# A change to a kernel

A Trainium2 kernel in raw Bass. Each change is traced through the code before it is run; then its result is given, and at the end why.

## The inputs

From the reference program:

~~~python
D_MODEL = 1024
BATCH = 1
SEQ = 256
DEPTH = 1
N_META = 16
NORM_EPS = 1e-5
GLA_HEADS = 4
GLA_KEY = D_MODEL // 2
GLA_VAL = D_MODEL
GLA_DK = GLA_KEY // GLA_HEADS
GLA_DV = GLA_VAL // GLA_HEADS
GLA_GATE_RANK = 16
GLA_GATE_NORM = 16.0
GLA_CHUNK = 64
RWKV_HEAD = 64
RWKV_WIDTH = D_MODEL
RWKV_HEADS = RWKV_WIDTH // RWKV_HEAD
RWKV_DECAY_RANK = 64
RWKV_A_RANK = 64
RWKV_GATE_RANK = 160
RWKV_GN_EPS = 64e-5
N_EXPERTS = 32
TOP_K = 4
D_EXPERT = D_MODEL
SWIGLU_LIMIT = 7.0
SWIGLU_ALPHA = 1.702
IN_SPLITS = (GLA_KEY, GLA_KEY, GLA_VAL, GLA_VAL, GLA_GATE_RANK,
             RWKV_WIDTH, RWKV_WIDTH, RWKV_WIDTH, RWKV_DECAY_RANK, RWKV_A_RANK, RWKV_GATE_RANK,
             D_MODEL, D_MODEL)
D_IN = sum(IN_SPLITS)
kernel_name = 'hybrid_gla_rwkv7_moe_block'
~~~

The reference program's inputs, by name, type and shape:

~~~text
x: float32 [1, 256, 1024]
meta_tokens: float32 [16, 1024]
norm_mix_g: float32 [1, 1024]
w_in: float32 [1, 1024, 8496]
w_gla_a2: float32 [1, 16, 512]
b_gla_a: float32 [1, 512]
gla_norm_g: float32 [1, 256]
w_gla_o: float32 [1, 1024, 1024]
mu_r: float32 [1, 1024]
mu_k: float32 [1, 1024]
mu_v: float32 [1, 1024]
mu_w: float32 [1, 64]
mu_a: float32 [1, 64]
mu_g: float32 [1, 160]
w_decay2: float32 [1, 64, 1024]
b_decay: float32 [1, 1024]
w_a2: float32 [1, 64, 1024]
b_a: float32 [1, 1024]
w_gate2: float32 [1, 160, 1024]
k_k: float32 [1, 1024]
k_a: float32 [1, 1024]
r_k: float32 [1, 16, 64]
ln_x_g: float32 [1, 1024]
ln_x_b: float32 [1, 1024]
w_rwkv_o: float32 [1, 1024, 1024]
w_out: float32 [1, 1024, 1024]
norm_ffn_g: float32 [1, 1024]
w_router: float32 [1, 1024, 32]
b_router: float32 [1, 32]
w_exp_gu: float32 [1, 32, 1024, 2048]
b_exp_gu: float32 [1, 32, 2048]
w_exp_down: float32 [1, 32, 1024, 1024]
b_exp_down: float32 [1, 32, 1024]
norm_final_g: float32 [1024]
~~~

## The kernel

This version passes the check below. Parts that the changes do not touch are left out, as marked.

~~~python
import concourse.bass as bass
from concourse import mybir
from contextlib import ExitStack
import numpy as np
P = 128
D = 1024
SEQ = 256
N_META = 16
T = SEQ + N_META
KC = D // P
CHUNK = 64
PAD = -N_META % CHUNK
NCHUNK = (T + PAD) // CHUNK
TP = NCHUNK * CHUNK
GH, GDK, GDV = 4, 128, 256
HEAD = 64
NORM_EPS = 1e-5
RWKV_GN_EPS = 64e-5
GATE_NORM = 16.0
DECAY_SCALE = float(np.exp(-0.5))
NE = 32
TOPK = 4
FE = 1024
LIMIT = 7.0
ALPHA = 1.702
SLOTS = 64
BLOCKS = SEQ // SLOTS
ITEMS = NE + SEQ * TOPK // SLOTS + 1
PIECE = 4096
RING = 6
TILE = 32
LEVELS = 5
PARAMS = {}
# ... lines 34 to 39 left out
NPARAM = _at
MU = PARAMS["mu_r"]
CONSTS = {}
# ... lines 43 to 47 left out
NCONST = _at
MOE_CONSTS = {}
# ... lines 50 to 53 left out
NMOE_CONST = _at
def constants():
# ... lines 56 to 66 left out
    slots = np.tile(np.arange(SLOTS)[None, :], (P, 2))
# ... lines 68 to 71 left out
def block_kernel(nc, A):
    f32, i32, u32 = mybir.dt.float32, mybir.dt.int32, mybir.dt.uint32
    ALU, ACT, AX = mybir.AluOpType, mybir.ActivationFunctionType, mybir.AxisListType
    ds = bass.ds
    with ExitStack() as ctx:
        ctx.enter_context(nc.allow_non_contiguous_dma("rows of a piece"))
        FLOATS = 53000
        arena = ctx.enter_context(nc.sbuf_tensor("arena", [P, FLOATS], f32))
        ps = ctx.enter_context(nc.psum_tensor("ps", [P, 8 * 512], f32))
        sems = {}
        def sem(name):
            if name not in sems:
                sems[name] = ctx.enter_context(nc.semaphore(name))
            return sems[name]
        def at(off, *shape):
            n = int(np.prod(shape))
            assert off + n <= FLOATS
            v = arena[:, off:off + n]
            if len(shape) == 2:
                v = v.rearrange("p (a b) -> p a b", a=shape[0])
            elif len(shape) == 3:
                v = v.rearrange("p (a b c) -> p a b c", a=shape[0], b=shape[1])
            return v
        def bank(b, *shape):
            n = int(np.prod(shape))
            v = ps[:, 512 * b:512 * b + n]
            if len(shape) == 2:
                v = v.rearrange("p (a b) -> p a b", a=shape[0])
            elif len(shape) == 3:
                v = v.rearrange("p (a b c) -> p a b c", a=shape[0], b=shape[1])
            return v
        used = [0]
        def take(n):
            used[0] += n
            return used[0] - n
# ... lines 107 to 121 left out
        def late(n):
            if isinstance(n, int) and n == NCHUNK:
                return at(o_late + 4 * SEQ // CHUNK * TP, 4 * SEQ // CHUNK, CHUNK)
            return late_rows[:, :, ds(CHUNK * n, CHUNK)]
        def in_rows(x):
            return x.rearrange("p u (b t) -> p u b t", t=CHUNK)
        def by_unit(n):
            return late(n).rearrange("p (u b) t -> p u b t", u=4)
        par = at(o_par, NPARAM)
        om = at(o_om, NPARAM - MU)
        def pcol(name, m=0, n=P):
            return par[0:n, PARAMS[name] + m:PARAMS[name] + m + 1]
        def omcol(name, m=0, n=P):
            c = PARAMS[name] - MU + m
            return om[0:n, c:c + 1]
        def const(name, n):
            return at(o_const + CONSTS[name], n)
        ident, ones, half_ones = const("ident", P), const("ones", P), const("half_ones", P)
# ... lines 140 to 146 left out
        def piece(j, n, w):
            return at(ring[j], n, w)
# ... lines 149 to 151 left out
        GA = slice(32, 48)
# ... lines 153 to 175 left out
        g_ffn = at(o_u, D)
        mused = [o_gv]
        def mtake(n):
            mused[0] += n
            assert mused[0] <= o_gv + 5 * KC * TP
            return mused[0] - n
# ... lines 182 to 184 left out
        b_dn = at(mtake(D), D)
        assert mused[0] <= o_ra
        mused[0] = o_ra
        u2 = at(mtake(2 * D), 2, D)
        b_gu = at(mtake(2 * FE), 2 * FE)
        assert mused[0] <= o_rr
        acc = at(mtake(2 * D), 2, D)
        g_fin = at(mtake(D), D)
        before = at(o_mc + MOE_CONSTS["before"], P)
        slot_ids = at(o_mc + MOE_CONSTS["slot_ids"], BLOCKS * 2 * SLOTS)
        row_id = at(o_mc + MOE_CONSTS["row_id"], 1)
        ids = at(o_mc + MOE_CONSTS["ids"], P)
        logits, chosen, comb, pos = (at(mtake(2 * NE), 2, NE) for _ in range(4))
        rs2 = at(mtake(2), 2)
# ... lines 199 to 201 left out
        probs, negmax, psums = at(mtake(8), 2, 4), at(mtake(2), 2), at(mtake(2), 2)
        one_hot, weighted = (at(mtake(2 * TOPK * NE), 2, TOPK, NE) for _ in range(2))
# ... lines 204 to 211 left out
        combT = at(mtake(2 * P), 2, P)
        sel = at(mtake(SLOTS), SLOTS)
        gat = at(mtake(2 * SLOTS), 2, SLOTS)
        scat = at(mtake(4 * SLOTS), 2, 2 * SLOTS)
        lused = [o_late]
        def ltake(n):
            lused[0] += n
            assert lused[0] <= o_late + 3 * KC * SEQ
            return lused[0] - n
        scatT = at(ltake(2 * P), 2, P)
        xg = at(ltake(512), 512)
        xT = at(ltake(512), 4, 2, SLOTS)
        h_gate, h_sig, h_up = (at(ltake(512), 512) for _ in range(3))
        actT = at(ltake(512), 4, 2, SLOTS)
        ye = at(ltake(512), 512)
# ... lines 227 to 229 left out
            def __init__(self, eng, name):
                self.eng, self.sem, self.base, self.n = eng, sem(name), 0, 0
            def done(self, ins):
                ins.then_inc(self.sem, 1)
                self.n += 1
            def wait(self):
                self.eng.wait_ge(self.sem, self.base + self.n)
            def link(self, ins):
                self.done(ins)
                self.wait()
            def enter(self, i, per):
                self.start, self.n, self.per = self.n, 0, per
                self.base = self.start + i * per
            def leave(self, trips):
                assert self.n == self.per, (self.n, self.per)
                self.base, self.n = 0, self.start + trips * self.per
        PRODUCTS = {"h_sumsq": 1, "small_projected": 2, "lora_projected": 8, "gate_projected": 4, "g_sumsq": 1, "y_sum": 1, "y_sumsq": 1, "bonus_sum": 1, "out_gate": 1, "logits": 1, "h2_sumsq": 1, "h2_turned": 2, "counted": 1, "items_spread": 1, "comb_turned": 1, "dn_bias": 1}
        def product(name, n=1):
            names = list(PRODUCTS)
            return sum(PRODUCTS[x] for x in names[:names.index(name)]) + n
        def credit(eng, *names):
            for name in names:
                eng.sem_inc(sem(name), 1)
        def after(eng, name, n):
            eng.wait_ge(sem(name), n + 1)
        def apart(eng, name):
            eng.sem_inc(sem(name), 1)
        block = ctx.enter_context(nc.Block())
        A_ = A
        @block.sync
        def _(sp):
# ... lines 261 to 275 left out
            with sp.Fori(1, KC // 2) as i:
                for odd, j, first in ((0, 0, 1), (1, 3, 0)):
                    sp.wait_ge(sem(f"slot{j}_free"), first + i)
                    sp.dma_start(piece(j, KC, 384), A_["w_rwkv"][ds(2 * i + odd, 1)].rearrange("a p k n -> (a p) k n")
                                 ).then_inc(sem(f"slot{j}"), 16)
# ... lines 281 to 290 left out
            FREE = {0: 8, 1: 5, 2: 5, 3: 7, 4: 0, 5: 0}
            def first_load(j):
                if FREE[j]:
                    sp.wait_ge(sem(f"slot{j}_free"), FREE[j])
                if j < 4:
                    src = A_["w_gu"][0, 256 * j:256 * j + 256, :].rearrange("(k p) n -> p k n", p=P)
                    sp.dma_start(piece(j, 2, 2048), src).then_inc(sem(f"slot{j}"), 16)
                else:
                    src = A_["w_dn"][0, 512 * (j - 4):512 * (j - 4) + 512, :].rearrange("(k p) n -> p k n", p=P)
                    sp.dma_start(piece(j, 4, 1024), src).then_inc(sem(f"slot{j}"), 16)
# ... lines 301 to 309 left out
            sp.wait_ge(sem("items_ready"), 1)
# ... lines 311 to 326 left out
        def _(pe):
            mm, tr = nc.tensor.matmul, nc.tensor.transpose
            credit(pe, "act_turned")
            def project(dst, lhs, rhs):
                for k in range(KC):
                    last = mm(dst, lhs(k), rhs(k), start=(k == 0), stop=(k == KC - 1))
                return last
            pe.wait_ge(sem("params_loaded"), 32)
            pe.wait_ge(sem("h_squared"), 1)
            project(bank(0, T), lambda k: ones, lambda k: rv_sq[:, k, :]).then_inc(sem("product"), 1)
# ... lines 337 to 341 left out
            last.then_inc(sem("product"), 1)
            project(bank(2, T), lambda k: small[:, k, 128:256], lambda k: uT[:, k, :]).then_inc(sem("product"), 1)
# ... lines 344 to 352 left out
                   ).then_inc(sem("product"), 1)
# ... lines 354 to 357 left out
                   ).then_inc(sem("product"), 1)
# ... lines 359 to 402 left out
            def fill(u):
                late_half(NCHUNK, 2, 2, 2 * u)
                late_half(NCHUNK, 2, 2, 2 * u + 1)
            def chunk_products(n, sn, c, sc, piece_at=None):
                prep, turn = n is not None, c is not None
                def since(name, k):
                    if not (isinstance(k, int) and k == 0):
                        pe.wait_ge(sem(name), k)
                def turned(b, src):
                    for m, h in pairs:
                        last = mm(bank(b, KC, CHUNK)[h, m, :], src[h, m, :], half_ident[h, :], start=True, stop=True)
                    last.then_inc(sem("turned"), 1)
                def level(l, second):
                    if second:
                        pe.wait_ge(sem("prod_ready"), LEVELS * n + l)
                    else:
                        pe.wait_ge(sem("inv_ready"), LEVELS * n + l)
                    apart(pe, "pe_passed")
                    for m, q in tiles:
                        if second:
                            last = mm(bank(5, KC, TILE)[q, m, :], prod[q, m, :], tileT[q, m, :], start=True, stop=True)
                        else:
                            last = mm(bank(4, KC, TILE)[q, m, :], low_at[q, l - 1, m, :], tile[q, m, :], start=True, stop=True)
                    last.then_inc(sem("step_product" if second else "level_product"), 1)
# ... lines 427 to 444 left out
                    last.then_inc(sem("product"), 1)
# ... lines 446 to 564 left out
            def by_head(src, name):
                for m in range(KC):
                    last = mm(bank(4, KC, SEQ)[:, m, :], half_ones, src[:, m, :], start=True, stop=True)
                last.then_inc(sem("product"), 1)
            def out_unit(odd, u, b0, src):
                w = piece(3 * odd, KC, 512)
                return project(bank(b0, 4, SEQ)[:, u, :], lambda k: w[:, k, P * u:P * u + P], lambda k: src[:, k, real])
# ... lines 572 to 595 left out
            last.then_inc(sem("product"), 1)
# ... lines 597 to 606 left out
                    logits_.then_inc(sem("product"), 1)
# ... lines 608 to 613 left out
                    squares.then_inc(sem("product"), 1)
            for n, (src, ready) in ((1, (ra, "r_branch")), (2, (rr, "mixed"))):
                pe.wait_ge(sem(ready), 1)
                for odd, j, first in ((0, 0, 6), (1, 3, 5)):
                    pe.wait_ge(sem(f"slot{j}"), 16 * (first + n))
                    for u in range(4):
                        last = out_unit(odd, u, (0, 4, 0)[n] + 2 * odd, src)
# ... lines 621 to 628 left out
                last.then_inc(sem("product"), 1)
# ... lines 630 to 633 left out
            mm(bank(4, 3, NE)[:, 2, :], ones, chosen[:, 0, :], start=True, stop=False)
            mm(bank(4, 3, NE)[:, 2, :], ones, chosen[:, 1, :], start=False, stop=True).then_inc(sem("product"), 1)
            def gather(n):
                pe.wait_ge(sem("gather_ready"), n)
                for blk in range(2):
                    for half in range(2):
                        last = mm(bank(2, 512)[64 * half:64 * half + 64, :], gat[:, blk, :],
                                  u2[:, blk, 512 * half:512 * half + 512], start=(blk == 0), stop=(blk == 1))
                last.then_inc(sem("gathered"), 1)
            def turn_x(n):
                pe.wait_ge(sem("xg_ready"), n)
                for q in range(4):
                    last = tr(bank(3, 4, P)[:, q, :], xg[:, P * q:P * q + P], ident)
                last.then_inc(sem("x_turned"), 1)
            def scatter():
                for blk in range(2):
                    for half in range(2):
                        h = slice(64 * half, 64 * half + 64)
                        last = mm(bank(4 + 2 * blk + half, 512), scatT[h, blk, :], ye[h, :], start=True, stop=True)
                last.then_inc(sem("scattered"), 1)
            pe.wait_ge(sem("u2_ready"), 2)
            pe.wait_ge(sem("h2_kept"), 2)
            gather(1)
            turn_x(1)
            pe.wait_ge(sem("extra_items"), 1)
            mm(bank(0, 2, P)[:, 0, :], bc_e, ident, start=True, stop=True)
            mm(bank(0, 2, P)[:, 1, :], bc_b, ident, start=True, stop=True).then_inc(sem("product"), 1)
            pe.wait_ge(sem("comb_ready"), 1)
            for blk in range(2):
                last = tr(bank(1, 2, P)[0:NE, blk, :], comb[:, blk, :], ident)
            last.then_inc(sem("product"), 1)
            pe.wait_ge(sem("combT_ready"), 1)
            pe.wait_ge(sem("moe_loaded"), 48)
            for blk in range(2):
                for half in range(2):
                    last = mm(bank(4 + 2 * blk + half, 512), combT[0:NE, blk, :], b_dn[0:NE, 512 * half:512 * half + 512],
                              start=True, stop=True)
            last.then_inc(sem("product"), 1)
            pe.wait_ge(sem("loop_buffers"), 1)
            n_items = pe.value_load(nitems.bitcast(i32)[0:1, 0:1], min_val=NE, max_val=ITEMS)
            with pe.Fori(0, n_items) as w:
                pe.wait_ge(sem("x_ready"), w + 1)
                pe.wait_ge(sem("select_ready"), w + 1)
                after(pe, "act_ready", w)
                for b in range(2):
                    for half in range(2):
                        mm(bank(b, 512)[64 * half:64 * half + 64, :], sel, b_gu[:, FE * b + 512 * half:FE * b + 512 * half + 512],
                           start=True, stop=False)
                for k in range(KC):
                    j, first = k // 2, (8, 5, 5, 7)[k // 2]
                    if k % 2 == 0:
                        pe.wait_ge(sem(f"slot{j}"), 16 * w + 16 * (first + 1))
                    wk = piece(j, 2, 2048)
                    for b in range(2):
                        for half in range(2):
                            last = mm(bank(b, 512)[64 * half:64 * half + 64, :], xT[:, k % 4, k // 4, :],
                                      wk[:, k % 2, FE * b + 512 * half:FE * b + 512 * half + 512],
                                      start=False, stop=(k == KC - 1))
                    if k % 2:
                        last.then_inc(sem(f"slot{j}_free"), 1)
                after(pe, "ye_ready", w)
                after(pe, "scatT_ready", w)
                after(pe, "acc_added", w)
                scatter()
                gather(w + 2)
                turn_x(w + 2)
                after(pe, "acc_added", w + 1)
                for blk in range(2):
                    last = tr(bank(4, 2, P)[:, blk, :], scat[:, blk, :], ident)
                last.then_inc(sem("scat_turned"), 1)
                after(pe, "act_ready", w + 1)
# ... lines 705 to 716 left out
                                  wk[:, k % 4, 512 * half:512 * half + 512], start=(k == 0), stop=(k == KC - 1))
                    if k % 4 == 3:
                        last.then_inc(sem(f"slot{j}_free"), 1)
            after(pe, "ye_ready", n_items)
            after(pe, "scatT_ready", n_items)
            after(pe, "acc_added", n_items)
            scatter()
        @block.scalar
        def _(act):
            own = Own(act, "act_own")
# ... lines 727 to 731 left out
            f(eps[:, 3:4], eps[:, 0:1], ACT.Sqrt)
            act.wait_ge(sem("product"), product("h_sumsq", 1))
            f(rs1, bank(0, T), ACT.Sqrt, scale=1.0 / D, bias=eps[:, 0:1]).then_inc(sem("h_std"), 1)
            act.wait_ge(sem("one_minus"), 1)
            smalls = ((waT, 128, "mu_wa", 0), (sg[:, 0, :], 128, "mu_g", 0), (sg[:, 1, :], 32, "mu_g", 1))
            for n, (dst, rows, mu, m) in enumerate(smalls):
                if n < 2:
                    act.wait_ge(sem("product"), product("small_projected", n + 1))
                else:
                    act.wait_ge(sem("slot0_free"), 1)
                f(dst[0:rows, :], bank(1 + n, T)[0:rows, :], ACT.Copy, scale=omcol(mu, m, rows)).then_inc(sem("small_part"), 1)
                if n == 0:
                    act.wait_ge(sem("small_evacuated"), 1)
                    f(waT[0:64, :], waT[0:64, :], ACT.Tanh).then_inc(sem("wa_ready"), 1)
            f(gaT[GA, :], bank(3, T)[GA, :], ACT.Copy).then_inc(sem("ga_ready"), 1)
            act.wait_ge(sem("small_evacuated"), 3)
            own.done(f(sg[:, 0, :], sg[:, 0, :], ACT.Sigmoid))
            own.done(f(sg[0:32, 1, :], sg[0:32, 1, :], ACT.Sigmoid))
            act.wait_ge(sem("pads_cleared"), 1)
            for m in range(KC):
                act.wait_ge(sem("product"), product("lora_projected", m + 1))
                b = 4 + 2 * (m % 2)
                f(ra[:, m, PAD:], bank(b, T), ACT.Sigmoid, bias=pcol("b_decay", m)).then_inc(sem("lora_evacuated"), 1)
                f(rb[:, m, PAD:], bank(b + 1, T), ACT.Sigmoid, bias=pcol("b_a", m)).then_inc(sem("lora_evacuated"), 1)
            for h in range(GH):
                act.wait_ge(sem("product"), product("gate_projected", h + 1))
                f(g_abs[:, h, :], bank(h, T), ACT.Abs, bias=pcol("b_gla_a", h)).then_inc(sem("gate_read"), 1)
            act.wait_ge(sem("gate_read"), GH)
# ... lines 760 to 804 left out
                def copy(dst, src, needed, k, ready):
                    act.wait_ge(sem(needed), k)
                    apart(act, "act_passed")
                    f(dst, src, ACT.Copy).then_inc(sem(ready), 1)
                def keep_late(n, b):
                    f(late(n)[:, 8 * b:8 * b + 8, :], bank(b, 8, CHUNK), ACT.Copy).then_inc(sem("late_evacuated"), 1)
# ... lines 811 to 825 left out
                    act.wait_ge(sem("product"), product("g_sumsq", 1))
# ... lines 827 to 864 left out
            act.wait_ge(sem("slot2_free"), 5)
            f(late(NCHUNK)[:, 8:16, :], bank(1, 8, CHUNK), ACT.Copy).then_inc(sem("late_evacuated"), 1)
            act.wait_ge(sem("state_ready"), NCHUNK)
            act.dma_start(w_gate2[:, 0, :], A_["w_gate2"][0:128, :]).then_inc(sem("gate2_loaded"), 16)
# ... lines 869 to 873 left out
            f(late(3), late(3), ACT.Sigmoid).then_inc(sem("gates_ready"), 1)
            act.wait_ge(sem("product"), product("y_sumsq", 1))
            f(rk[:, :, real], bank(4, KC, SEQ), ACT.Sqrt, scale=1.0 / HEAD, bias=eps[:, 1:2]).then_inc(sem("y_std"), 1)
            act.dma_start(hT[:, :, :], A_["hT"]).then_inc(sem("h_loaded"), 16)
            f(late(4), late(4), ACT.Sigmoid)
# ... lines 879 to 884 left out
            act.dma_start(w_r[:, :, :], A_["w_router"]).then_inc(sem("router_loaded"), 16)
            act.dma_start(b_r, A_["b_router"].broadcast_to((P, NE))).then_inc(sem("router_loaded"), 16)
            act.dma_start(at(o_mc, NMOE_CONST), A_["moe_consts"]).then_inc(sem("router_loaded"), 16)
            act.dma_start(b_dn[0:NE, :], A_["b_dn"]).then_inc(sem("moe_loaded"), 16)
            act.wait_ge(sem("slot2_free"), 5)
            act.dma_start(g_ffn, A_["norm_ffn_g"].broadcast_to((P, D))).then_inc(sem("g_ffn_loaded"), 16)
            act.wait_ge(sem("b_gu_cleared"), 1)
            act.dma_start(b_gu[0:NE, :], A_["b_gu"]).then_inc(sem("moe_loaded"), 16)
            for half in range(2):
                us = slice(4 * half, 4 * half + 4)
                act.wait_ge(sem("h2_ready"), half + 1)
                f(rv[:, us, real], h2T[:, us, :], ACT.Square).then_inc(sem("h2_squared"), 1)
            act.wait_ge(sem("product"), product("h2_sumsq", 1))
            f(rs2, bank(6, 2, 512)[:, :, 0:1].rearrange("p a b -> p (a b)"), ACT.Sqrt, scale=1.0 / D, bias=eps[:, 0:1]
              ).then_inc(sem("h2_std"), 1)
            act.wait_ge(sem("product"), product("h2_sumsq", 1))
            act.dma_start(g_fin[:, :], A_["norm_final_g"].broadcast_to((P, D))).then_inc(sem("moe_loaded"), 16)
            act.wait_ge(sem("h2_rstd"), 1)
            for blk in range(2):
                act.wait_ge(sem("product"), product("h2_turned", blk + 1))
                f(u2[:, blk, :], bank(2 * blk, D), ACT.Copy, scale=rs2[:, blk:blk + 1]).then_inc(sem("u2_scaled"), 1)
            for blk in range(2):
                f(acc[:, blk, :], bank(2 * blk, D), ACT.Copy).then_inc(sem("h2_kept"), 1)
            act.wait_ge(sem("top_ready"), 1)
            for blk in range(2):
# ... lines 910 to 912 left out
                ins.then_inc(sem("probs_ready"), 1)
            def keep_x(n):
                act.wait_ge(sem("gathered"), n)
                f(xg, bank(2, 512), ACT.Copy).then_inc(sem("xg_ready"), 1)
                act.wait_ge(sem("x_turned"), n)
                f(xT.rearrange("p a b c -> p (a b c)"), bank(3, 512), ACT.Copy).then_inc(sem("x_ready"), 1)
            keep_x(1)
            act.wait_ge(sem("product"), product("comb_turned", 1))
            f(combT[0:NE, :, :], bank(1, 2, P)[0:NE, :, :], ACT.Copy).then_inc(sem("combT_ready"), 1)
            act.wait_ge(sem("items_ready"), 1)
            n_items = act.value_load(nitems.bitcast(i32)[0:1, 0:1], min_val=NE, max_val=ITEMS)
            with act.Fori(0, n_items) as w:
                act.wait_ge(sem("gate_clamped"), w + 1)
                f(h_sig, h_gate, ACT.Sigmoid, scale=ALPHA).then_inc(sem("gate_sigmoid"), 1)
                keep_x(w + 2)
                act.wait_ge(sem("scat_turned"), w + 1)
                f(scatT.rearrange("p a b -> p (a b)"), bank(4, 2 * P), ACT.Copy).then_inc(sem("scatT_ready"), 1)
                after(act, "act_turned", w + 1)
                f(actT.rearrange("p a b c -> p (a b c)"), bank(2, 512), ACT.Copy).then_inc(sem("actT_ready"), 1)
                act.wait_ge(sem("slot5_free"), w + 1)
                f(ye, bank(3, 512), ACT.Copy).then_inc(sem("ye_ready"), 1)
            after(act, "acc_added", n_items + 1)
            for blk in range(2):
                own.done(f(fin[:, blk, :], acc[:, blk, :], ACT.Square, accum_out=fss[:, blk:blk + 1]))
            own.wait()
            f(frs, fss, ACT.Sqrt, scale=1.0 / D, bias=eps[:, 0:1]).then_inc(sem("final_std"), 1)
        @block.vector
        def _(dve):
            v = nc.vector
            own = Own(dve, "dve_own")
            link, done = own.link, own.done
            credit(dve, "gla_qk_evacuated", "rkv_evacuated", "act_ready")
            done(v.memset(eps[:, 0:1], NORM_EPS))
            done(v.memset(eps[:, 1:2], RWKV_GN_EPS))
            own.wait()
# ... lines 948 to 974 left out
            def chunks_of(x, n):
                return x.rearrange("p n (c t) -> p (n c) t", t=CHUNK)
            def spread(x, n):
                return chunks_of(x, n)[:, :, CHUNK // 2 - 1:CHUNK // 2].broadcast_to((P, n * NCHUNK, CHUNK))
            def boundary(dst, x, n):
                by = x.rearrange("p n (c t) -> p n c t", t=CHUNK)
                link(v.tensor_tensor(dst.rearrange("p n (c o) -> p n c o", o=1), by[:, :, :, CHUNK - 1:CHUNK],
                                     by[:, :, :, CHUNK // 2 - 1:CHUNK // 2], ALU.subtract))
                link(v.tensor_tensor(dst[:, :, 0:NCHUNK - 1].rearrange("p n (c o) -> p n c o", o=1),
                                     dst[:, :, 0:NCHUNK - 1].rearrange("p n (c o) -> p n c o", o=1),
                                     by[:, :, 1:, CHUNK // 2 - 1:CHUNK // 2], ALU.add))
# ... lines 986 to 1008 left out
                    v.tensor_tensor(k, bank(4 * odd + 1, T), k, ALU.mult).then_inc(sem("gla_qk_evacuated"), 1)
# ... lines 1010 to 1042 left out
                    v.scalar_tensor_tensor(row(ra), row(ra), -1.0, rn, ALU.mult, ALU.mult).then_inc(sem("rkv_evacuated"), 1)
# ... lines 1044 to 1052 left out
            def over_units(x):
                return x.broadcast_to((P, KC, TILE))
# ... lines 1055 to 1096 left out
            def double(n, l):
                dve.wait_ge(sem("step_product"), LEVELS * n + l)
                link(v.tensor_tensor(tileT, bank(5, KC, TILE), tileT, ALU.add))
                v.transpose(tile.rearrange("p a b -> p (a b)"), tileT.rearrange("p a b -> p (a b)")
                            ).then_inc(sem("inv_ready"), 1)
# ... lines 1102 to 1131 left out
            dve.wait_ge(sem("product"), product("y_sum", 1))
# ... lines 1133 to 1138 left out
            dve.wait_ge(sem("product"), product("bonus_sum", 1))
# ... lines 1140 to 1143 left out
            dve.wait_ge(sem("product"), product("out_gate", 1))
# ... lines 1145 to 1161 left out
            g_cols = par[:, PARAMS["norm_ffn_g"]:PARAMS["norm_ffn_g"] + KC].rearrange("p (k n) -> p k n", n=1)
            v.tensor_tensor(w_r, w_r, g_cols.broadcast_to((P, KC, NE)), ALU.mult).then_inc(sem("w_r_scaled"), 1)
            dve.wait_ge(sem("h_loaded"), 32)
            for odd, j, first in ((0, 0, 8), (1, 3, 7)):
                us = slice(4 * odd, 4 * odd + 4)
                dve.wait_ge(sem(f"slot{j}_free"), first)
                v.tensor_tensor(h2T[:, us, :], bank(2 * odd, 4, SEQ), h2T[:, us, :], ALU.add).then_inc(sem("h2_ready"), 1)
            for x in (h_up, h_gate, scatT, ye, item_b[:, 0:NE]):
                done(v.memset(x, 0.0))
            done(v.tensor_copy(item_e[:, 0:NE], ids[:, 0:NE]))
            dve.wait_ge(sem("h2_std"), 1)
            v.reciprocal(rs2, rs2).then_inc(sem("h2_rstd"), 1)
            dve.wait_ge(sem("h2_rstd"), 1)
            dve.wait_ge(sem("product"), product("logits", 1))
            for blk in range(2):
                done(v.scalar_tensor_tensor(logits[:, blk, :], bank(4 + blk, NE), rs2[:, blk:blk + 1], b_r, ALU.mult, ALU.add))
# ... lines 1178 to 1193 left out
            link(v.tensor_tensor(weighted[:, :, 0:2, :], one_hot[:, :, 0:2, :], one_hot[:, :, 2:4, :], ALU.add))
            v.tensor_tensor(chosen.rearrange("p a (b e) -> p a b e", b=1), weighted[:, :, 0:1, :], weighted[:, :, 1:2, :],
                            ALU.add).then_inc(sem("chosen_ready"), 1)
            dve.wait_ge(sem("chosen_ready"), 1)
            dve.wait_ge(sem("product"), product("counted", 1))
            link(v.scalar_tensor_tensor(pos, bank(4, 3, NE)[:, 0:2, :], 1.0, chosen, ALU.add, ALU.mult))
            done(v.tensor_scalar(pos, pos, -1.0, None, ALU.add))
            link(v.tensor_copy(count, bank(4, 3, NE)[:, 2, :]))
            for blk in range(2):
                ins = v.tensor_scalar(gat[:, blk, :], slot_ids[:, 0:SLOTS], pos[:, blk, 0:1], None, ALU.is_equal)
                if blk == 0:
                    done(ins)
            ins.then_inc(sem("gather_ready"), 1)
            link(v.tensor_scalar(extra, count, float(SLOTS), None, ALU.is_gt))
            for b in range(2, BLOCKS):
# ... lines 1209 to 1218 left out
            link(v.tensor_scalar(bc_e, ones, item_eb[:, 0:1], None, ALU.mult))
            v.tensor_scalar(bc_b, ones, item_eb[:, 1:2], None, ALU.mult).then_inc(sem("extra_items"), 1)
            link(v.tensor_scalar(nitems[:, 1:2], ends[:, NE - 1:NE], float(NE), None, ALU.add))
            done(v.tensor_copy(nitems.bitcast(i32)[:, 0:1], nitems[:, 1:2]))
            dve.wait_ge(sem("product"), product("items_spread", 1))
            done(v.tensor_copy(item_e[:, NE:], bank(0, 2, P)[:, 0, :]))
            link(v.tensor_scalar(item_b[:, NE:], bank(0, 2, P)[:, 1, :], float(2 * SLOTS), None, ALU.mult))
            link(v.tensor_copy(item_ei.bitcast(i32), item_e))
            v.tensor_copy(item_bi.bitcast(i32), item_b).then_inc(sem("items_ready"), 1)
            dve.wait_ge(sem("probs_ready"), 2)
            link(v.reciprocal(psums, psums))
            for blk in range(2):
                done(v.tensor_scalar(probs[:, blk, :], probs[:, blk, :], psums[:, blk:blk + 1], None, ALU.mult))
# ... lines 1232 to 1237 left out
            v.tensor_tensor(comb.rearrange("p a (b e) -> p a b e", b=1), one_hot[:, :, 0:1, :], one_hot[:, :, 1:2, :],
                            ALU.add).then_inc(sem("comb_ready"), 1)
            dve.wait_ge(sem("comb_ready"), 1)
            dve.wait_ge(sem("items_ready"), 1)
            def item(w):
                e = dve.value_load(item_ei.bitcast(i32)[0:1, ds(w, 1)], min_val=0, max_val=NE - 1)
                first = dve.value_load(item_bi.bitcast(i32)[0:1, ds(w, 1)], min_val=0, max_val=(BLOCKS - 1) * 2 * SLOTS)
                return e, first
            def select_tokens(e, first):
                for blk in range(2):
                    ins = v.tensor_scalar(gat[:, blk, :], slot_ids[:, ds(first, SLOTS)], pos[:, blk, ds(e, 1)], None,
                                          ALU.is_equal)
                ins.then_inc(sem("gather_ready"), 1)
            def select_results(w, e, first):
                for blk in range(2):
                    v.tensor_scalar(scat[:, blk, :], slot_ids[:, ds(first, 2 * SLOTS)], pos[:, blk, ds(e, 1)],
                                    comb[:, blk, ds(e, 1)], ALU.is_equal, ALU.mult)
                v.tensor_scalar(sel, row_id[:, 0:1].broadcast_to((P, SLOTS)), item_e[:, ds(w, 1)], None, ALU.is_equal
                                ).then_inc(sem("select_ready"), 1)
            e, first = item(0)
            select_results(0, e, first)
            v.memset(h_sig[:, 0:1], 0.0).then_inc(sem("loop_buffers"), 1)
            dve.wait_ge(sem("product"), product("dn_bias", 1))
            dve.wait_ge(sem("h2_kept"), 2)
            v.tensor_tensor(acc.rearrange("p a d -> p (a d)"), bank(4, 2 * D), acc.rearrange("p a d -> p (a d)"), ALU.add
                            ).then_inc(sem("acc_added"), 1)
            dve.wait_ge(sem("acc_added"), 1)
            n_items = dve.value_load(nitems.bitcast(i32)[0:1, 0:1], min_val=NE, max_val=ITEMS)
            def add_scattered(n):
                dve.wait_ge(sem("scattered"), n)
                for q in range(4):
                    part = acc.rearrange("p a (h d) -> p (a h) d", h=2)[:, q, :]
                    ins = v.tensor_tensor(part, bank(4 + q, 512), part, ALU.add)
                ins.then_inc(sem("acc_added"), 1)
            with dve.Fori(0, n_items) as w:
                own.enter(w, 2)
# ... lines 1274 to 1283 left out
                after(dve, "gate_sigmoid", w + 1)
                v.tensor_tensor(h_up, h_up, h_sig, ALU.mult).then_inc(sem("act_ready"), 1)
                add_scattered(w + 1)
                dve.wait_ge(sem("scat_turned"), w + 1)
                select_results(w + 1, e, first)
            own.leave(0)
            add_scattered(n_items + 1)
            dve.wait_ge(sem("final_std"), 1)
# ... lines 1292 to 1297 left out
        def _(pool):
            g = nc.gpsimd
            pool.wait_ge(sem("factors_done"), 1)
            def chunk_extras(n):
                cols = ds(CHUNK * n, CHUNK)
                if not isinstance(n, int):
                    pool.wait_ge(sem("g_increment"), n)
                g.tensor_copy(g_v, gv[:, :, cols])
                g.tensor_copy(g_k, gk[:, :, cols])
                g.tensor_copy(g_q, gq[:, :, cols]).then_inc(sem("staged_pool"), 1)
                pool.wait_ge(sem("low_ready"), n + 1)
                for l in range(1, LEVELS):
                    ins = g.tensor_tensor(low_at[:, l - 1, :, :], low, levels[:, l:l + 1, :].broadcast_to((P, KC, TILE)),
                                          ALU.mult)
                ins.then_inc(sem("level_ready"), 1)
                pool.wait_ge(sem("g_scores_read"), n + 1)
                apart(pool, "pool_passed")
                g.affine_select(out=g_a[0:64, :, :], in_=g_a[0:64, :, :], compare_op=ALU.is_ge, fill=0.0, base=0,
                                pattern=[[0, GH], [1, CHUNK]], channel_multiplier=-1).then_inc(sem("g_a_ready"), 1)
            chunk_extras(0)
            with pool.Fori(1, NCHUNK) as n:
                chunk_extras(n)
            pool.wait_ge(sem("g_ffn_loaded"), 16)
            for blk in range(2):
                pool.wait_ge(sem("u2_scaled"), blk + 1)
                g.tensor_tensor(u2[:, blk, :], u2[:, blk, :], g_ffn, ALU.mult).then_inc(sem("u2_ready"), 1)
def kernel(**inputs):
    import concourse.bacc as _bacc
    from concourse import mybir as _mybir
    from concourse.bass_utils import run_bass_kernel_spmd as _run
    x = {k: np.asarray(v) for k, v in inputs.items()}
    f = {k: (v[0] if k not in ("x", "meta_tokens", "norm_final_g") else v) for k, v in x.items()}
    def kmajor(w):
        return np.ascontiguousarray(w.reshape(KC, P, -1).transpose(1, 0, 2))
    w_in = f["w_in"]
    names = ("gq", "gk", "gv", "gr", "ga", "rr", "rk", "rv", "rw", "ra", "rg", "gate_gla", "gate_rwkv")
    sizes = (512, 512, 1024, 1024, 16, 1024, 1024, 1024, 64, 64, 160, 1024, 1024)
    ends = np.cumsum(sizes)
    W = {n: w_in[:, e - s:e] for n, s, e in zip(names, sizes, ends)}
    def units(v):
        v = np.asarray(v).reshape(-1)
        if v.size % P:
            v = np.concatenate([v, np.zeros(-v.size % P, v.dtype)])
        return v.reshape(-1, P).T
    consts, moe_consts = constants()
    mid = [W[n][:, 512 * j:512 * j + 512] for n in ("gr", "gate_gla", "gate_rwkv") for j in range(2)]
    mid += [f[n][:, 512 * j:512 * j + 512] for n in ("w_gla_o", "w_rwkv_o", "w_out") for j in range(2)]
    f["mu_wa"] = np.concatenate([f["mu_w"], f["mu_a"]], -1)
    arrays = {
        "hT": kmajor(np.concatenate([x["meta_tokens"], x["x"][0]], 0).T),
        "consts": consts,
        "moe_consts": moe_consts,
        "params": np.ascontiguousarray(np.concatenate([units(f[n]) for n in PARAMS], 1)),
        "w_small": kmajor(np.concatenate([W[n] for n in ("rw", "ra", "rg", "ga")], 1)),
        "w_gla_a2": f["w_gla_a2"], "w_wa2": np.concatenate([f["w_decay2"], f["w_a2"]], 0), "w_gate2": f["w_gate2"],
        "w_gla": np.stack([kmajor(np.concatenate([W["gq"][:, P * h:P * h + P], W["gk"][:, P * h:P * h + P],
                                                  W["gv"][:, GDV * h:GDV * h + GDV]], 1)) for h in range(GH)]),
        "w_rwkv": np.stack([kmajor(np.concatenate([W[n][:, P * m:P * m + P] for n in ("rk", "rr", "rv")], 1))
                            for m in range(KC)]),
        "w_mid": np.stack([kmajor(w) for w in mid]),
        "w_router": kmajor(f["w_router"]),
        "b_router": f["b_router"].reshape(1, NE),
        "norm_ffn_g": f["norm_ffn_g"].reshape(1, D),
        "w_gu": f["w_exp_gu"], "b_gu": f["b_exp_gu"], "w_dn": f["w_exp_down"], "b_dn": f["b_exp_down"],
        "norm_final_g": f["norm_final_g"].reshape(1, D),
    }
    nc = _bacc.Bacc("TRN2", target_bir_lowering=False, num_devices=1)
    ins, aps = {}, {}
    for name, a in arrays.items():
        a = np.ascontiguousarray(a)
        ins[f"in_{name}"] = a
        aps[name] = nc.dram_tensor(f"in_{name}", a.shape, _mybir.dt.from_np(a.dtype), kind="ExternalInput").ap()
    aps["out"] = nc.dram_tensor("out_0", (SEQ, D), _mybir.dt.float32, kind="ExternalOutput").ap()
    block_kernel(nc, aps)
    r = _run(nc, [ins], core_ids=[0])
    return r.results[0]["out_0"].reshape(1, SEQ, D)
~~~

## The check

Each version is built for the chip and then run in the instruction-level simulator with its race detector on. The run must end, and the outputs must be finite and agree with the reference within bounds. A version can fail by a data race, a semaphore race, a deadlock, NaN or inf, wrong values, a read of memory that it has not written, or a refusal by the build. The simulator fills memory that was never written with NaN and refuses most reads of bytes that still belong to an earlier tile.

## Change 1, to the kernel above

~~~diff
--- before.py
+++ after.py
@@ -243,7 +243,7 @@
             def leave(self, trips):
                 assert self.n == self.per, (self.n, self.per)
                 self.base, self.n = 0, self.start + trips * self.per
-        PRODUCTS = {"h_sumsq": 1, "small_projected": 2, "lora_projected": 8, "gate_projected": 4, "g_sumsq": 1, "y_sum": 1, "y_sumsq": 1, "bonus_sum": 1, "out_gate": 1, "logits": 1, "h2_sumsq": 1, "h2_turned": 2, "counted": 1, "items_spread": 1, "comb_turned": 1, "dn_bias": 1}
+        PRODUCTS = {"h_sumsq": 1, "small_projected": 2, "lora_projected": 8, "gate_projected": 4, "g_sumsq": 1, "y_sum": 1, "y_sumsq": 1, "bonus_sum": 1, "out_gate": 1, "logits": 1, "h2_sumsq": 1, "h2_turned": 2, "counted": 1, "items_spread": 1}
         def product(name, n=1):
             names = list(PRODUCTS)
             return sum(PRODUCTS[x] for x in names[:names.index(name)]) + n
@@ -645,40 +645,32 @@
                 for q in range(4):
                     last = tr(bank(3, 4, P)[:, q, :], xg[:, P * q:P * q + P], ident)
                 last.then_inc(sem("x_turned"), 1)
-            def scatter():
+            def scatter(biases=False):
                 for blk in range(2):
                     for half in range(2):
                         h = slice(64 * half, 64 * half + 64)
-                        last = mm(bank(4 + 2 * blk + half, 512), scatT[h, blk, :], ye[h, :], start=True, stop=True)
+                        last = mm(bank(4 + 2 * blk + half, 512), scatT[h, blk, :], ye[h, :], start=True, stop=not biases)
+                if biases:
+                    pe.wait_ge(sem("combT_ready"), 1)
+                    for blk in range(2):
+                        for half in range(2):
+                            last = mm(bank(4 + 2 * blk + half, 512), combT[0:NE, blk, :],
+                                      b_dn[0:NE, 512 * half:512 * half + 512], start=False, stop=True)
                 last.then_inc(sem("scattered"), 1)
-            pe.wait_ge(sem("u2_ready"), 2)
+            pe.wait_ge(sem("u2_ready"), 1)
+            pe.wait_ge(sem("u2_ready_dve"), 1)
             pe.wait_ge(sem("h2_kept"), 2)
             gather(1)
-            turn_x(1)
             pe.wait_ge(sem("extra_items"), 1)
             mm(bank(0, 2, P)[:, 0, :], bc_e, ident, start=True, stop=True)
             mm(bank(0, 2, P)[:, 1, :], bc_b, ident, start=True, stop=True).then_inc(sem("product"), 1)
-            pe.wait_ge(sem("comb_ready"), 1)
-            for blk in range(2):
-                last = tr(bank(1, 2, P)[0:NE, blk, :], comb[:, blk, :], ident)
-            last.then_inc(sem("product"), 1)
-            pe.wait_ge(sem("combT_ready"), 1)
+            turn_x(1)
             pe.wait_ge(sem("moe_loaded"), 48)
-            for blk in range(2):
-                for half in range(2):
-                    last = mm(bank(4 + 2 * blk + half, 512), combT[0:NE, blk, :], b_dn[0:NE, 512 * half:512 * half + 512],
-                              start=True, stop=True)
-            last.then_inc(sem("product"), 1)
             pe.wait_ge(sem("loop_buffers"), 1)
             n_items = pe.value_load(nitems.bitcast(i32)[0:1, 0:1], min_val=NE, max_val=ITEMS)
             with pe.Fori(0, n_items) as w:
                 pe.wait_ge(sem("x_ready"), w + 1)
-                pe.wait_ge(sem("select_ready"), w + 1)
                 after(pe, "act_ready", w)
-                for b in range(2):
-                    for half in range(2):
-                        mm(bank(b, 512)[64 * half:64 * half + 64, :], sel, b_gu[:, FE * b + 512 * half:FE * b + 512 * half + 512],
-                           start=True, stop=False)
                 for k in range(KC):
                     j, first = k // 2, (8, 5, 5, 7)[k // 2]
                     if k % 2 == 0:
@@ -688,9 +680,15 @@
                         for half in range(2):
                             last = mm(bank(b, 512)[64 * half:64 * half + 64, :], xT[:, k % 4, k // 4, :],
                                       wk[:, k % 2, FE * b + 512 * half:FE * b + 512 * half + 512],
-                                      start=False, stop=(k == KC - 1))
+                                      start=(k == 0), stop=(k == KC - 1))
                     if k % 2:
                         last.then_inc(sem(f"slot{j}_free"), 1)
+                    if k == 1:
+                        pe.wait_ge(sem("select_ready"), w + 1)
+                        for b in range(2):
+                            for half in range(2):
+                                mm(bank(b, 512)[64 * half:64 * half + 64, :], sel,
+                                   b_gu[:, FE * b + 512 * half:FE * b + 512 * half + 512], start=False, stop=False)
                 after(pe, "ye_ready", w)
                 after(pe, "scatT_ready", w)
                 after(pe, "acc_added", w)
@@ -698,6 +696,7 @@
                 gather(w + 2)
                 turn_x(w + 2)
                 after(pe, "acc_added", w + 1)
+                pe.wait_ge(sem("scat_ready"), w + 1)
                 for blk in range(2):
                     last = tr(bank(4, 2, P)[:, blk, :], scat[:, blk, :], ident)
                 last.then_inc(sem("scat_turned"), 1)
@@ -717,10 +716,14 @@
                                   wk[:, k % 4, 512 * half:512 * half + 512], start=(k == 0), stop=(k == KC - 1))
                     if k % 4 == 3:
                         last.then_inc(sem(f"slot{j}_free"), 1)
+            after(pe, "act_ready", n_items)
+            for blk in range(2):
+                last = tr(bank(1, 2, P)[0:NE, blk, :], comb[:, blk, :], ident)
+            last.then_inc(sem("comb_turned"), 1)
             after(pe, "ye_ready", n_items)
             after(pe, "scatT_ready", n_items)
             after(pe, "acc_added", n_items)
-            scatter()
+            scatter(biases=True)
         @block.scalar
         def _(act):
             own = Own(act, "act_own")
@@ -900,10 +903,11 @@
             act.wait_ge(sem("product"), product("h2_sumsq", 1))
             act.dma_start(g_fin[:, :], A_["norm_final_g"].broadcast_to((P, D))).then_inc(sem("moe_loaded"), 16)
             act.wait_ge(sem("h2_rstd"), 1)
+            act.wait_ge(sem("product"), product("h2_turned", 1))
+            f(u2[:, 0, :], bank(0, D), ACT.Copy, scale=rs2[:, 0:1]).then_inc(sem("u2_scaled"), 1)
             for blk in range(2):
-                act.wait_ge(sem("product"), product("h2_turned", blk + 1))
-                f(u2[:, blk, :], bank(2 * blk, D), ACT.Copy, scale=rs2[:, blk:blk + 1]).then_inc(sem("u2_scaled"), 1)
-            for blk in range(2):
+                if blk:
+                    act.wait_ge(sem("u2_ready_dve"), 1)
                 f(acc[:, blk, :], bank(2 * blk, D), ACT.Copy).then_inc(sem("h2_kept"), 1)
             act.wait_ge(sem("top_ready"), 1)
             for blk in range(2):
@@ -917,8 +921,6 @@
                 act.wait_ge(sem("x_turned"), n)
                 f(xT.rearrange("p a b c -> p (a b c)"), bank(3, 512), ACT.Copy).then_inc(sem("x_ready"), 1)
             keep_x(1)
-            act.wait_ge(sem("product"), product("comb_turned", 1))
-            f(combT[0:NE, :, :], bank(1, 2, P)[0:NE, :, :], ACT.Copy).then_inc(sem("combT_ready"), 1)
             act.wait_ge(sem("items_ready"), 1)
             n_items = act.value_load(nitems.bitcast(i32)[0:1, 0:1], min_val=NE, max_val=ITEMS)
             with act.Fori(0, n_items) as w:
@@ -931,6 +933,8 @@
                 f(actT.rearrange("p a b c -> p (a b c)"), bank(2, 512), ACT.Copy).then_inc(sem("actT_ready"), 1)
                 act.wait_ge(sem("slot5_free"), w + 1)
                 f(ye, bank(3, 512), ACT.Copy).then_inc(sem("ye_ready"), 1)
+            act.wait_ge(sem("comb_turned"), 1)
+            f(combT[0:NE, :, :], bank(1, 2, P)[0:NE, :, :], ACT.Copy).then_inc(sem("combT_ready"), 1)
             after(act, "acc_added", n_items + 1)
             for blk in range(2):
                 own.done(f(fin[:, blk, :], acc[:, blk, :], ACT.Square, accum_out=fss[:, blk:blk + 1]))
@@ -941,7 +945,7 @@
             v = nc.vector
             own = Own(dve, "dve_own")
             link, done = own.link, own.done
-            credit(dve, "gla_qk_evacuated", "rkv_evacuated", "act_ready")
+            credit(dve, "gla_qk_evacuated", "rkv_evacuated", "act_ready", "acc_added")
             done(v.memset(eps[:, 0:1], NORM_EPS))
             done(v.memset(eps[:, 1:2], RWKV_GN_EPS))
             own.wait()
@@ -1194,6 +1198,9 @@
             link(v.tensor_tensor(weighted[:, :, 0:2, :], one_hot[:, :, 0:2, :], one_hot[:, :, 2:4, :], ALU.add))
             v.tensor_tensor(chosen.rearrange("p a (b e) -> p a b e", b=1), weighted[:, :, 0:1, :], weighted[:, :, 1:2, :],
                             ALU.add).then_inc(sem("chosen_ready"), 1)
+            dve.wait_ge(sem("product"), product("h2_turned", 2))
+            dve.wait_ge(sem("g_ffn_loaded"), 16)
+            v.scalar_tensor_tensor(u2[:, 1, :], bank(2, D), rs2[:, 1:2], g_ffn, ALU.mult, ALU.mult).then_inc(sem("u2_ready_dve"), 1)
             dve.wait_ge(sem("chosen_ready"), 1)
             dve.wait_ge(sem("product"), product("counted", 1))
             link(v.scalar_tensor_tensor(pos, bank(4, 3, NE)[:, 0:2, :], 1.0, chosen, ALU.add, ALU.mult))
@@ -1225,20 +1232,6 @@
             link(v.tensor_scalar(item_b[:, NE:], bank(0, 2, P)[:, 1, :], float(2 * SLOTS), None, ALU.mult))
             link(v.tensor_copy(item_ei.bitcast(i32), item_e))
             v.tensor_copy(item_bi.bitcast(i32), item_b).then_inc(sem("items_ready"), 1)
-            dve.wait_ge(sem("probs_ready"), 2)
-            link(v.reciprocal(psums, psums))
-            for blk in range(2):
-                done(v.tensor_scalar(probs[:, blk, :], probs[:, blk, :], psums[:, blk:blk + 1], None, ALU.mult))
-            own.wait()
-            for blk in range(2):
-                for k in range(TOPK):
-                    done(v.tensor_scalar(weighted[:, blk, k, :], one_hot[:, blk, k, :], probs[:, blk, k:k + 1], None, ALU.mult))
-            own.wait()
-            link(v.tensor_tensor(one_hot[:, :, 0:2, :], weighted[:, :, 0:2, :], weighted[:, :, 2:4, :], ALU.add))
-            v.tensor_tensor(comb.rearrange("p a (b e) -> p a b e", b=1), one_hot[:, :, 0:1, :], one_hot[:, :, 1:2, :],
-                            ALU.add).then_inc(sem("comb_ready"), 1)
-            dve.wait_ge(sem("comb_ready"), 1)
-            dve.wait_ge(sem("items_ready"), 1)
             def item(w):
                 e = dve.value_load(item_ei.bitcast(i32)[0:1, ds(w, 1)], min_val=0, max_val=NE - 1)
                 first = dve.value_load(item_bi.bitcast(i32)[0:1, ds(w, 1)], min_val=0, max_val=(BLOCKS - 1) * 2 * SLOTS)
@@ -1248,20 +1241,33 @@
                     ins = v.tensor_scalar(gat[:, blk, :], slot_ids[:, ds(first, SLOTS)], pos[:, blk, ds(e, 1)], None,
                                           ALU.is_equal)
                 ins.then_inc(sem("gather_ready"), 1)
-            def select_results(w, e, first):
-                for blk in range(2):
-                    v.tensor_scalar(scat[:, blk, :], slot_ids[:, ds(first, 2 * SLOTS)], pos[:, blk, ds(e, 1)],
-                                    comb[:, blk, ds(e, 1)], ALU.is_equal, ALU.mult)
+            def select_row(w):
                 v.tensor_scalar(sel, row_id[:, 0:1].broadcast_to((P, SLOTS)), item_e[:, ds(w, 1)], None, ALU.is_equal
                                 ).then_inc(sem("select_ready"), 1)
+            def select_results(e, first):
+                for blk in range(2):
+                    ins = v.tensor_scalar(scat[:, blk, :], slot_ids[:, ds(first, 2 * SLOTS)], pos[:, blk, ds(e, 1)],
+                                          comb[:, blk, ds(e, 1)], ALU.is_equal, ALU.mult)
+                ins.then_inc(sem("scat_ready"), 1)
+            dve.wait_ge(sem("items_ready"), 1)
+            select_row(0)
+            v.memset(h_sig[:, 0:1], 0.0).then_inc(sem("loop_buffers"), 1)
+            dve.wait_ge(sem("probs_ready"), 2)
+            link(v.reciprocal(psums, psums))
+            for blk in range(2):
+                done(v.tensor_scalar(probs[:, blk, :], probs[:, blk, :], psums[:, blk:blk + 1], None, ALU.mult))
+            own.wait()
+            for blk in range(2):
+                for k in range(TOPK):
+                    done(v.tensor_scalar(weighted[:, blk, k, :], one_hot[:, blk, k, :], probs[:, blk, k:k + 1], None, ALU.mult))
+            own.wait()
+            link(v.tensor_tensor(one_hot[:, :, 0:2, :], weighted[:, :, 0:2, :], weighted[:, :, 2:4, :], ALU.add))
+            v.tensor_tensor(comb.rearrange("p a (b e) -> p a b e", b=1), one_hot[:, :, 0:1, :], one_hot[:, :, 1:2, :],
+                            ALU.add).then_inc(sem("comb_ready"), 1)
+            dve.wait_ge(sem("comb_ready"), 1)
             e, first = item(0)
-            select_results(0, e, first)
-            v.memset(h_sig[:, 0:1], 0.0).then_inc(sem("loop_buffers"), 1)
-            dve.wait_ge(sem("product"), product("dn_bias", 1))
+            select_results(e, first)
             dve.wait_ge(sem("h2_kept"), 2)
-            v.tensor_tensor(acc.rearrange("p a d -> p (a d)"), bank(4, 2 * D), acc.rearrange("p a d -> p (a d)"), ALU.add
-                            ).then_inc(sem("acc_added"), 1)
-            dve.wait_ge(sem("acc_added"), 1)
             n_items = dve.value_load(nitems.bitcast(i32)[0:1, 0:1], min_val=NE, max_val=ITEMS)
             def add_scattered(n):
                 dve.wait_ge(sem("scattered"), n)
@@ -1285,7 +1291,8 @@
                 v.tensor_tensor(h_up, h_up, h_sig, ALU.mult).then_inc(sem("act_ready"), 1)
                 add_scattered(w + 1)
                 dve.wait_ge(sem("scat_turned"), w + 1)
-                select_results(w + 1, e, first)
+                select_row(w + 1)
+                select_results(e, first)
             own.leave(0)
             add_scattered(n_items + 1)
             dve.wait_ge(sem("final_std"), 1)
@@ -1318,9 +1325,8 @@
             with pool.Fori(1, NCHUNK) as n:
                 chunk_extras(n)
             pool.wait_ge(sem("g_ffn_loaded"), 16)
-            for blk in range(2):
-                pool.wait_ge(sem("u2_scaled"), blk + 1)
-                g.tensor_tensor(u2[:, blk, :], u2[:, blk, :], g_ffn, ALU.mult).then_inc(sem("u2_ready"), 1)
+            pool.wait_ge(sem("u2_scaled"), 1)
+            g.tensor_tensor(u2[:, 0, :], u2[:, 0, :], g_ffn, ALU.mult).then_inc(sem("u2_ready"), 1)
 def kernel(**inputs):
     import concourse.bacc as _bacc
     from concourse import mybir as _mybir
~~~

### Trace

1. Hunks in order.
 - `PRODUCTS`: loses its last two names.
 - `scatter(biases)`: banks 4 to 7, `combT`, `b_dn`.
 - PE prologue: `u2_ready` 1 plus new `u2_ready_dve`; bank 0 spread before `turn_x(1)`; the comb transpose and bias matmuls leave.
 - PE loop: bias matmul on `sel` moves after k=1, with the `select_ready` wait; new `scat_ready` wait.
 - PE tail: comb transpose into bank 1, `comb_turned`, `scatter(biases=True)`.
 - ACT: `u2` block 0 only; `acc` block 1 waits `u2_ready_dve`; `combT` copy moves after the loop.
 - DVE: credit on `acc_added`; `u2` block 1 from bank 2; comb arithmetic moved after `loop_buffers`; `select_row` and `select_results` split; first `acc` add removed.
 - Pool: block 0 only.

2. `PRODUCTS`. `product()` sums the names before the one asked for. The two removed names stood last, and their two increments and both waits go with them. `h2_turned`, `counted` and `items_spread` keep their numbers. Closed.

3. `u2` block 1 on DVE. `scalar_tensor_tensor(u2[:, 1, :], bank(2, D), rs2[:, 1:2], g_ffn, ...)` has shapes [128,1024] throughout, with one PSUM tensor input and one SBUF tensor. The Trainium skill's PSUM page allows VectorE at most one PSUM tensor, so the operands are legal. Banks 2 and 3 are complete by `product("h2_turned", 2)`; `g_ffn` by its DMA count 16; `rs2` by DVE's earlier wait on `h2_rstd`. The old bytes under `u2` are `ra`, whose PE reads precede `h2_turned` in PE order.

4. Can ACT and DVE touch banks 2/3 together? ACT's `bank(2*blk, D)` copy for blk=1 follows `act.wait_ge(sem("u2_ready_dve"), 1)`, so it follows the DVE read. ACT's two block 0 reads use banks 0 and 1. The PSUM collision rule is satisfied. Then `gather(1)` overwrites bank 2 after `u2_ready_dve` 1 and `h2_kept` 2, both readers finished.

5. Does that wait make a cycle? DVE reaches the instruction after `chosen_ready`; the ACT results that DVE's printed lines need before it (`h2_std`) are earlier in ACT's queue. `g_ffn_loaded` comes from a DMA issued earlier by ACT. DVE then waits `counted`, which PE issues after `chosen_ready` and before its `u2` waits. ACT goes on to `top_ready`, already raised within the routing lines, partly left out. No cycle in printed lines.

6. PE prologue. `gather(1)` needs `gather_ready` 1, from DVE after `counted`. `extra_items` comes later on DVE with no printed dependence on `turn_x`. Bank 0's readers finished by `h2_kept` 2. DVE reads the spread, raises `items_ready`, runs `select_row(0)`, then `loop_buffers`. ACT raises `probs_ready` before `keep_x(1)`, so DVE's later comb work is not held by `turn_x`. `moe_loaded` 48 is `b_dn`, `b_gu`, `g_fin`, 3 x 16.

7. Trip 0 on PE. Is bank 0 overwritten while DVE still reads the spread? The `select_ready` wait moved down, but `loop_buffers` precedes the loop and sits after DVE's `items_ready`. The memsets of `scatT` and `ye` are earlier too, under `own` waits. Closed by `pe.wait_ge(sem("loop_buffers"), 1)`.

8. Accumulation in banks 0 and 1. At k=0 each of four (b, half) outputs starts with `start=True`; halves occupy partitions 0-63 and 64-127, separate quadrants, so one start clears nothing of the other. k=1 adds, `sel` adds with `start=False`, k=2 to 7 add, and stop is at k=7. `slot0_free` is incremented on the k=1 matmul, which is the last reader of piece 0. The sum has the same terms.

9. `sel` and `scat` counts. Before the loop `select_ready`=1 and `scat_ready`=1; DVE trip w makes each w+2. PE trip w waits w+1: 1 at trip 0, 18 at trip 17, n_items at the last. DVE overwrites both after `scat_turned` w+1, whose PE instruction follows the `sel` matmul and is the last `scat` read. Matmuls complete in program order by the TensorE page. Closed.

10. `acc_added`. The credit gives 1 in place of the bias add. PE trip 0 waits 1, met at once. Are banks 4 to 7 free? DVE's reads of banks 4 and 5 precede `loop_buffers`, ACT's read of 6 and 7 precedes `h2_std`, hence also `loop_buffers`. PE then waits w+2, reached by DVE's add of trip w. At the tail PE waits n_items+1, and ACT waits n_items+2 = 1 + n_items + 1. Counts agree.

11. `acc` itself. ACT writes it, and DVE waits `h2_kept` 2 before the loop. Trip w's add follows `scattered` w+1, which PE raised only after waiting `acc_added` w+1, so the previous in-place add has landed. The removed self-wait had guarded only the removed add.

12. Moved comb arithmetic. `weighted` and `one_hot` are reused after `chosen_ready` was waited for, so no read of the old contents is pending. `comb` is complete at `comb_ready` before `select_results`. `items_ready` is waited before `select_row` and before `item(0)` loads. The loop reuses e and first loaded in left-out lines, as arguments that keep their meaning.

13. PE tail reading `comb` without `comb_ready`. Suspicion: nothing orders it. PE has waited `scat_ready` 1, raised by an instruction issued after DVE waited `comb_ready`, and n_items is at least 32. Ordered.

14. Bank 1 in the tail. `after(pe, "act_ready", n_items)` is n_items+1: a credit plus all trips, after DVE's use of the hidden banks in the partly hidden trip body, the same signal that frees them for each next trip. ACT copies after `comb_turned`; PE does not write bank 1 again.

15. Final scatter. Start matmuls to banks 4 to 7 with K=64 cover all 128 output partitions; then K=32 products of `combT[0:NE]` and `b_dn[0:NE]` add with `start=False`. Banks 5 and 7 receive row tile 64 first and row tile 0 afterwards. The PSUM page warns of simultaneous writes by different row tiles. Between bank 5's two writes stand 6, 7 and bias 4; between bank 7's stand biases 4, 5 and 6, each 512 columns, plus the semaphore wait. No two-at-once pair is adjacent. ACT reaches the copy after its loop without needing this scatter, so `combT_ready` arrives. `b_dn` and `combT` have their own `mtake` ranges and no printed loop line writes them.

16. Weighing: no fault survives. DVE's final add and ACT's norm follow `scattered` n_items+1, and the bias is added once. The riskiest new access is PE's late `comb` transpose into bank 1, closed by `after(pe, "act_ready", n_items)` and the `scat_ready` wait. Residual risk lies in row-tile overlap and hidden loop lines. Forecast: the check passes.

Verdict before the run: it passes the check (chance of passing: 87 in 100).

### Result

The version passed the check.

## Why change 1 passed

A near version failed with a data race:

~~~text
PsumBankConflict: PSUM bank conflict (core 0): DVE READ(ps) and the earlier Activation READ(ps) both use PSUM bank 2, partitions 0-31, and nothing orders them: the earlier instruction is Activation instruction #222 and engine DVE is only synchronized with Activation instructions through #219.
Prior Instruction I-3493 : ACT Activation wait:S[product]>=24 out=[dt.float32@arena_set+42752:[[53000, 128], [1, 1024]]] in=[dt.float32@ps_set+1024:[[4096, 128], [1, 1024]], 0, 1, 0] func=ActivationFunctionType.Copy  update:S[h2_kept]++1
[cut]
~~~

From that version to this one:

~~~diff
--- before.py
+++ after.py
@@ -660,8 +660,7 @@
             pe.wait_ge(sem("u2_ready"), 1)
             pe.wait_ge(sem("u2_ready_dve"), 1)
-            pe.wait_ge(sem("h2_kept"), 1)
+            pe.wait_ge(sem("h2_kept"), 2)
             gather(1)
             pe.wait_ge(sem("extra_items"), 1)
-            pe.wait_ge(sem("h2_kept"), 2)
             mm(bank(0, 2, P)[:, 0, :], bc_e, ident, start=True, stop=True)
             mm(bank(0, 2, P)[:, 1, :], bc_b, ident, start=True, stop=True).then_inc(sem("product"), 1)
@@ -907,6 +906,7 @@
             act.wait_ge(sem("product"), product("h2_turned", 1))
             f(u2[:, 0, :], bank(0, D), ACT.Copy, scale=rs2[:, 0:1]).then_inc(sem("u2_scaled"), 1)
-            act.wait_ge(sem("product"), product("h2_turned", 2))
-            for blk in (1, 0):
+            for blk in range(2):
+                if blk:
+                    act.wait_ge(sem("u2_ready_dve"), 1)
                 f(acc[:, blk, :], bank(2 * blk, D), ACT.Copy).then_inc(sem("h2_kept"), 1)
             act.wait_ge(sem("top_ready"), 1)
~~~

The riskiest spot is PSUM banks 2 and 3 holding block 1 of the turned h2. The change gives them two readers on different engines: DVE's new `v.scalar_tensor_tensor(u2[:, 1, :], bank(2, D), ...)` and ACT's copy `f(acc[:, blk, :], bank(2 * blk, D), ACT.Copy)`. The data that both read is complete at `product("h2_turned", 2)`. The PSUM page counts two engines on one bank and quadrant as a collision, reads against reads included, so data order is not enough.

The line that keeps them apart is `act.wait_ge(sem("u2_ready_dve"), 1)` under `if blk:`. DVE's read raises that semaphore on completion, so ACT's read of banks 2 and 3 follows it.

The near version lacked it: ACT waited only for `product("h2_turned", 2)` and copied blocks in the order `(1, 0)`. The message names that copy: I-3493, `wait:S[product]>=24`, input `ps` from element 1024 (bank 2), `S[h2_kept]++1`, against a DVE read of bank 2. 24 is h2_turned 2: 22 counts before it, plus 2.

In the starting kernel ACT alone read these banks for both `u2` and `acc`. The near version also split PE's `h2_kept` wait to suit its copy order; here both copies precede `gather(1)`, which overwrites bank 2.

The trace in hindsight. The forecast was right. Step 4 decided it: it named the ACT and DVE reads of banks 2/3 and the `u2_ready_dve` wait that orders them.

Step 10 holds: "ACT's read of 6 and 7 precedes `h2_std`" is sound, since the `rs2` instruction that raises `h2_std` is that read. Its counts recompute: 1 + n_items + 1 for ACT's last wait.

Step 15 closes row tiles by spacing of matmuls; the page asks for synchronization and gives no such distance. The pass shows only that the checker raised nothing; the chip was not run.

Steps 5, 12 and 14 rested partly on left-out routing and trip lines; the pass settles deadlock and race there for the simulator.

Step 16 put the greatest risk on the late `comb` transpose into bank 1, whereas the near version failed on bank 2, which step 4 covers.

To carry over. When a change moves one of two reads of a PSUM bank to another engine, check that a completion semaphore orders the two reads, because two engines reading one bank and quadrant collide even though neither writes.
